# Stick-breaking attention loop: softplus on ScalarE, reordered three-engine pipeline, aliased hi/lo buffers

A Trainium2 kernel in raw Bass, reviewed for correctness before it was run.

## The reference

~~~python
import math
import jax, jax.numpy as jnp
from jax import lax
import numpy as np
D_MODEL = 1024
BATCH = 1
SEQ = 512
DEPTH = 1
CHUNK = 64
MEM_LEN = 256
HEAD_DIM = 64
SB_HEADS = 8
SB_WIDTH = SB_HEADS * HEAD_DIM
POOL_WINDOWS = (2, 4, 8, 16)
POOL_GROUPS = 4
POOL_GROUP_DIM = 64
POOL_WIDTH = POOL_GROUPS * POOL_GROUP_DIM
X_HEADS = 4
X_WIDTH = X_HEADS * HEAD_DIM
N_BRANCH = 3
IN_COLS = 3 * SB_WIDTH + POOL_WIDTH + X_WIDTH + N_BRANCH * D_MODEL
Q_BLOCK = 128
N_GROUPS = 4
EXPERTS_PER_GROUP = 4
N_EXPERTS = N_GROUPS * EXPERTS_PER_GROUP
TOP_K = 2
EXPERT_FF = 512
EPS = 1e-6
kernel_name = "stickbreak_pool_memxattn_hiermoe_trunk"
def rmsnorm(x, g):
    xf = x.astype(jnp.float32)
    y = xf * lax.rsqrt(jnp.mean(xf * xf, axis=-1, keepdims=True) + EPS)
    return (y * g.astype(jnp.float32)).astype(x.dtype)
def stick_breaking_attention(q, k, v):
    B, H, S, Dh = q.shape
    nb = S // Q_BLOCK
    scale = Dh ** -0.5
    qb = q.reshape(B, H, nb, Q_BLOCK, Dh).transpose(2, 0, 1, 3, 4)
    key_pos = jnp.arange(S)
    def block(args):
        qi, i = args
        z = jnp.einsum('bhqd,bhkd->bhqk', qi, k).astype(jnp.float32) * scale
        q_pos = i * Q_BLOCK + jnp.arange(Q_BLOCK)
        strict = key_pos[None, :] < q_pos[:, None]
        log_1m = jnp.where(strict, jax.nn.log_sigmoid(-z), 0.0)
        tail = lax.cumsum(log_1m, axis=3, reverse=True) - log_1m
        a = jnp.where(strict, jnp.exp(jax.nn.log_sigmoid(z) + tail), 0.0)
        return jnp.einsum('bhqk,bhkd->bhqd', a.astype(v.dtype), v)
    out = lax.map(block, (qb, jnp.arange(nb)))
    return out.transpose(1, 2, 0, 3, 4).reshape(B, H, S, Dh)
def multiscale_pool(u, w_pool, pool_scale):
    B, S, _ = u.shape
    ug = u.reshape(B, S, POOL_GROUPS, POOL_GROUP_DIM)
    pos = jnp.arange(1, S + 1, dtype=jnp.float32)
    outs = []
    for g, w in enumerate(POOL_WINDOWS):
        ch = ug[:, :, g].astype(jnp.float32)
        c = jnp.cumsum(ch, axis=1)
        c_lag = jnp.pad(c, ((0, 0), (w, 0), (0, 0)))[:, :S]
        mean = (c - c_lag) / jnp.minimum(pos, w)[None, :, None]
        outs.append(mean - ch)
    d = jnp.stack(outs, axis=2).astype(u.dtype)
    y = jnp.einsum('bsgc,gcd->bsgd', d, w_pool)
    return y.reshape(B, S, POOL_WIDTH) * pool_scale
def memory_cross_attention(qx, mem_n, w_kv_mem):
    B, S, _ = qx.shape
    M = mem_n.shape[1]
    q = qx.reshape(B, S, X_HEADS, HEAD_DIM)
    kv = mem_n @ w_kv_mem
    k = kv[..., :X_WIDTH].reshape(B, M, X_HEADS, HEAD_DIM)
    v = kv[..., X_WIDTH:].reshape(B, M, X_HEADS, HEAD_DIM)
    s = jnp.einsum('bqhd,bmhd->bhqm', q, k).astype(jnp.float32) * (HEAD_DIM ** -0.5)
    p = jax.nn.softmax(s, axis=-1).astype(v.dtype)
    o = jnp.einsum('bhqm,bmhd->bqhd', p, v)
    return o.reshape(B, S, X_WIDTH)
def hybrid_mixer(h, mem_n, w_in, w_pool, pool_scale, w_kv_mem, w_up_sb, w_up_pool, w_up_x, w_out):
    B, S, _ = h.shape
    z = h @ w_in
    o = 0
    q = z[..., o:o + SB_WIDTH]; o += SB_WIDTH
    k = z[..., o:o + SB_WIDTH]; o += SB_WIDTH
    v = z[..., o:o + SB_WIDTH]; o += SB_WIDTH
    u = z[..., o:o + POOL_WIDTH]; o += POOL_WIDTH
    qx = z[..., o:o + X_WIDTH]; o += X_WIDTH
    g = z[..., o:o + N_BRANCH * D_MODEL]
    def heads(t):
        return t.reshape(B, S, SB_HEADS, HEAD_DIM).transpose(0, 2, 1, 3)
    sb = stick_breaking_attention(heads(q), heads(k), heads(v))
    sb = sb.transpose(0, 2, 1, 3).reshape(B, S, SB_WIDTH)
    pl = multiscale_pool(u, w_pool, pool_scale)
    xa = memory_cross_attention(qx, mem_n, w_kv_mem)
    gates = jax.nn.sigmoid(g.astype(jnp.float32)).astype(h.dtype).reshape(B, S, N_BRANCH, D_MODEL)
    merged = (gates[:, :, 0] * (sb @ w_up_sb)
              + gates[:, :, 1] * (pl @ w_up_pool)
              + gates[:, :, 2] * (xa @ w_up_x))
    return merged @ w_out
def hierarchical_moe(h, w_group, b_group, w_router, b_router, w_gate, w_up, w_down):
    B, S, D = h.shape
    t = h.reshape(-1, D)
    T = t.shape[0]
    gl = (t @ w_group).astype(jnp.float32) + b_group.astype(jnp.float32)
    gp = jax.nn.softmax(gl, axis=-1)
    g_idx = jnp.argmax(gl, axis=-1)
    g_prob = jnp.take_along_axis(gp, g_idx[:, None], axis=1)[:, 0]
    el = ((t @ w_router).astype(jnp.float32) + b_router.astype(jnp.float32)).reshape(T, N_GROUPS, EXPERTS_PER_GROUP)
    el_sel = jnp.take_along_axis(el, g_idx[:, None, None], axis=1)[:, 0]
    top_v, top_i = lax.top_k(el_sel, TOP_K)
    wts = jax.nn.softmax(top_v, axis=-1) * g_prob[:, None]
    e_idx = g_idx[:, None] * EXPERTS_PER_GROUP + top_i
    gate = jnp.sum(jax.nn.one_hot(e_idx, N_EXPERTS, dtype=jnp.float32) * wts[..., None], axis=1)
    gate = gate.astype(t.dtype)
    out = jnp.zeros_like(t)
    for e in range(N_EXPERTS):
        a = jax.nn.silu(t @ w_gate[e]) * (t @ w_up[e])
        out = out + gate[:, e:e + 1] * (a @ w_down[e])
    return out.reshape(B, S, D)
def setup_inputs(seed: int = 0) -> dict:
    key = jax.random.key(seed)
    ks = jax.random.split(key, 24)
    f = jnp.float32
    L, D = DEPTH, D_MODEL
    def nrm(k, shape, fan_in):
        return jax.random.normal(k, shape, f) * (fan_in ** -0.5)
    def gain(k, shape):
        return 1.0 + 0.02 * jax.random.normal(k, shape, f)
    return {
        "x": jax.random.normal(ks[0], (BATCH, SEQ, D), f),
        "mem": jax.random.normal(ks[1], (BATCH, MEM_LEN, D), f),
        "norm_mix": gain(ks[2], (L, D)),
        "norm_mem": gain(ks[3], (L, D)),
        "w_in": nrm(ks[4], (L, D, IN_COLS), D),
        "w_pool": nrm(ks[5], (L, POOL_GROUPS, POOL_GROUP_DIM, POOL_GROUP_DIM), POOL_GROUP_DIM),
        "pool_scale": gain(ks[6], (L, POOL_WIDTH)),
        "w_kv_mem": nrm(ks[7], (L, D, 2 * X_WIDTH), D),
        "w_up_sb": nrm(ks[8], (L, SB_WIDTH, D), SB_WIDTH),
        "w_up_pool": nrm(ks[9], (L, POOL_WIDTH, D), POOL_WIDTH),
        "w_up_x": nrm(ks[10], (L, X_WIDTH, D), X_WIDTH),
        "w_out": nrm(ks[11], (L, D, D), D),
        "norm_ffn": gain(ks[12], (L, D)),
        "w_group": nrm(ks[13], (L, D, N_GROUPS), D),
        "b_group": 0.01 * jax.random.normal(ks[14], (L, N_GROUPS), f),
        "w_router": nrm(ks[15], (L, D, N_EXPERTS), D),
        "b_router": 0.01 * jax.random.normal(ks[16], (L, N_EXPERTS), f),
        "w_gate": nrm(ks[17], (L, N_EXPERTS, D, EXPERT_FF), D),
        "w_up": nrm(ks[18], (L, N_EXPERTS, D, EXPERT_FF), D),
        "w_down": nrm(ks[19], (L, N_EXPERTS, EXPERT_FF, D), EXPERT_FF),
        "norm_final": gain(ks[20], (D,)),
    }
def reference(x, mem, norm_mix, norm_mem, w_in, w_pool, pool_scale, w_kv_mem, w_up_sb, w_up_pool,
              w_up_x, w_out, norm_ffn, w_group, b_group, w_router, b_router, w_gate, w_up, w_down,
              norm_final):
    for l in range(DEPTH):
        h = rmsnorm(x, norm_mix[l])
        mem_n = rmsnorm(mem, norm_mem[l])
        x = x + hybrid_mixer(h, mem_n, w_in[l], w_pool[l], pool_scale[l], w_kv_mem[l],
                             w_up_sb[l], w_up_pool[l], w_up_x[l], w_out[l])
        h = rmsnorm(x, norm_ffn[l])
        x = x + hierarchical_moe(h, w_group[l], b_group[l], w_router[l], b_router[l],
                                 w_gate[l], w_up[l], w_down[l])
    return rmsnorm(x, norm_final)
_drawn_inputs = setup_inputs
def setup_inputs(seed=0):
    import zlib
    import numpy as np
    out = dict(_drawn_inputs(seed))
    spreads = {}
    factors = {'norm_mix': 2.848,
     'norm_mem': 8.0,
     'pool_scale': 11.289,
     'b_group': 35.248,
     'b_router': 52.688,
     'norm_final': 8.689,
     'norm_ffn': 8.0}
    for name, (base, spread) in spreads.items():
        noise = np.random.default_rng([zlib.crc32(name.encode()), seed]).standard_normal(out[name].shape)
        drawn = base * np.exp(spread * noise) if base else spread * noise
        out[name] = __import__('jax').numpy.asarray(drawn.astype(out[name].dtype))
    for name, factor in factors.items():
        out[name] = (out[name] * factor).astype(out[name].dtype)
    return out
~~~

## The kernel before

This version passed the check below.

Parts that the change does not touch are left out, as marked.

~~~python
from contextlib import ExitStack
import concourse.bass as bass
from concourse import mybir
F32 = mybir.dt.float32
F32R = mybir.dt.float32r
BF16 = mybir.dt.bfloat16
I32 = mybir.dt.int32
U32 = mybir.dt.uint32
ALU = mybir.AluOpType
ACT = mybir.ActivationFunctionType
AX_X = mybir.AxisListType.X
P = 128
EPS = 1e-6
BIG = 1e30
NEG = -float(2 ** 100)
D = 1024
S = 512
MEM = 256
DH = 64
HEADS = 8
XHEADS = 4
SBW = 512
PW = 256
XW = 256
NG, EPG, NE, FF = 4, 4, 16, 512
KD = D // P
TB = S // P
MB = MEM // P
COL_K, COL_V, COL_U, COL_QX, COL_G = 512, 1024, 1536, 1792, 2048
SCALE = DH ** -0.5
OVER = (2 * S - 1) // P
TILES = NE + OVER
SLOT_TILES = TILES + 1
NO_ROW = 4 * S
CW = 2048
SPLIT = 3
RAW = 3
RAW_MOE = 12
RAW_OVER = 6
IN_FLIGHT = 4
FULL = 64
C_KM, C_VM, C_QX, C_U, C_V, C_PAIR = 0, 1, 2, 3, 4, 6
C_MERGE = C_PAIR + HEADS // 2
PER_DP = 6
C_OUT = C_MERGE + PER_DP * (KD // 2)
C_MOE = C_OUT + 4
PER_E = 6
C_OVER = C_MOE + PER_E * NE
assert PER_DP % SPLIT == 0 and PER_E % SPLIT == 0 and RAW_MOE == 2 * PER_E and NE % 2 == 0
ZOFF = {0: 0, 1: 512, 3: 896, 2: 1024}
ZN = {sb: S - P * sb for sb in range(TB)}
ZW = 1280
# ... lines 53 to 61 left out
def build_trunk(nc, x, mem, norm_mix, norm_mem, w_in, w_pool, pool_scale, w_kv_mem, w_up_sb,
# ... lines 63 to 77 left out
    KB = 1024
# ... lines 79 to 128 left out
    v_lo = sb("v_lo", [P, TB, SBW], F32R, "m", 40 * KB)
    q_hi = sb("q_hi", [P, 2, S], F32R, "m", 48 * KB)
    q_lo = sb("q_lo", [P, 2, S], F32R, "m", 52 * KB)
    k_hi = sb("k_hi", [P, 2, S], F32R, "m", 56 * KB)
    k_lo = sb("k_lo", [P, 2, S], F32R, "m", 60 * KB)
    sbT_hi = sb("sbT_hi", [P, 4, S], F32R, "m", 64 * KB)
    sbT_lo = sb("sbT_lo", [P, 4, S], F32R, "m", 72 * KB)
    plT_hi = sb("plT_hi", [P, 2, S], F32R, "m", 80 * KB)
    plT_lo = sb("plT_lo", [P, 2, S], F32R, "m", 84 * KB)
    xaT_hi = sb("xaT_hi", [P, 2, S], F32R, "m", 88 * KB)
    xaT_lo = sb("xaT_lo", [P, 2, S], F32R, "m", 92 * KB)
    memT_hi = sb("memT_hi", [P, KD, MEM], F32R, "m", 64 * KB)
    memT_lo = sb("memT_lo", [P, KD, MEM], F32R, "m", 72 * KB)
    pT_hi = sb("pT_hi", [P, 4, S], F32R, "m", 64 * KB)
    pT_lo = sb("pT_lo", [P, 4, S], F32R, "m", 72 * KB)
    mgT_hi = sb("mgT_hi", [P, KD, S], F32R, "m", 32 * KB)
    mgT_lo = sb("mgT_lo", [P, KD, S], F32R, "m", 48 * KB)
    xn = sb("xn", [P, TB, D], F32, "t", 0)
    memn = sb("memn", [P, MB, D], F32, "t", 16 * KB)
    junk = sb("junk", [P, D], F32, "t", 24 * KB)
    qx_hi = sb("qx_hi", [P, 2, S], F32R, "t", 0)
    qx_lo = sb("qx_lo", [P, 2, S], F32R, "t", 4 * KB)
    km_hi = sb("km_hi", [P, 2, MEM], F32R, "t", 8 * KB)
    km_lo = sb("km_lo", [P, 2, MEM], F32R, "t", 10 * KB)
    vm_hi = sb("vm_hi", [P, MB, XW], F32R, "t", 12 * KB)
    vm_lo = sb("vm_lo", [P, MB, XW], F32R, "t", 14 * KB)
    U0 = 16
    pool_u = sb("pool_u", [P, 2, U0 + S], F32, "t", 16 * KB)
    pool_a = sb("pool_a", [P, 2, U0 + S], F32, "t", 16 * KB + 4224)
    pool_b = sb("pool_b", [P, 2, U0 + S], F32, "t", 16 * KB + 8448)
    probs = sb("probs", [P, 8, MEM], F32, "t", 16 * KB)
    soft = sb("soft", [P, ZW], F32, "t", 0)
    attn = sb("attn", [P, ZW], F32, "t", 5 * KB)
    soft_hi = sb("soft_hi", [P, ZW], F32R, "t", 10 * KB)
    soft_lo = sb("soft_lo", [P, ZW], F32R, "t", 15 * KB)
    attn_hi = sb("attn_hi", [P, ZW], F32R, "t", 20 * KB)
    attn_lo = sb("attn_lo", [P, ZW], F32R, "t", 25 * KB)
    sig = sb("sig", [P, 3, 2, S], F32, "t", 0)
    merged = sb("merged", [P, 2, S], F32, "t", 12 * KB)
    branch = sb("branch", [P, 2, S], F32, "t", 16 * KB)
    gffn_bc = sb("gffn_bc", [P, D], F32, "t", 24 * KB)
    x2 = sb("x2", [P, TB, D], F32, "m", 0)
    h2 = sb("h2", [P, TB, D], F32, "m", 16 * KB)
    h2T = sb("h2T", [P, TB, KD, P], F32, "t", 0)
    rt = [sb(f"rt{i}", [P, TB, NE], F32, "t", 16 * KB + 256 * i) for i in range(16)]
    onehot_b = sb("onehot_b", [P, TB, NE], BF16, "t", 20 * KB)
    cmp_t = sb("cmp_t", [P, OVER, NE], F32, "t", 21 * KB)
    picked = sb("picked", [P, 2, TB, NE], F32, "t", 22 * KB)
    picked_slot = sb("picked_slot", [P, 2, TB, NE], F32, "t", 22 * KB + 512)
    at_part = sb("at_part", [P, 2 * TB, P], F32, "m", 80 * KB)
    at_tile = sb("at_tile", [P, 2 * TB, SLOT_TILES], F32, "m", 84 * KB)
    ex_before = sb("ex_before", [P, NE, NE], F32, "m", 85 * KB)
    raw_moe = [raw_a[:, s, :] for s in range(RAW)] + [
        sb(f"raw{RAW + s}", [P, CW], F32, region, o * KB)[:, :] for s, (region, o) in enumerate((
            ("m", 32), ("m", 40), ("m", 48),
            ("m", 16), ("m", 24),
            ("m", 88),
            ("t", 0), ("t", 8),
# ... lines 187 to 200 left out
    ps = nc.alloc_psum_tensor("ps", [P, 8 * 512], F32)
    def bank(b, n=1):
        return ps[:, 512 * b:512 * (b + n)]
    h2_rows = nc.dram_tensor("h2_rows", [S, D], F32, kind="Internal").ap()
    y_rows = nc.dram_tensor("y_rows", [2 * S, D], F32, kind="Internal").ap()
    ctx = ExitStack()
    with ctx:
        sems = {}
        def sem(name):
            sems[name] = ctx.enter_context(nc.semaphore(name))
# ... lines 211 to 235 left out
        hT_l = sem("hT_l")
        proj_h = sem("proj_h")
        proj_l = sem("proj_l")
        pool_d = sem("pool_d")
        pool_ps = sem("pool_ps")
        pool_h = sem("pool_h")
        pool_l = sem("pool_l")
        q_ps = sem("q_ps")
        qk_h = sem("qk_h")
        qk_l = sem("qk_l")
        xs_ps = sem("xs_ps")
        xs_max = sem("xs_max")
        xs_exp = sem("xs_exp")
        xs_norm = sem("xs_norm")
        xt_ps = sem("xt_ps")
        xt_h = sem("xt_h")
        xt_l = sem("xt_l")
        xo_ps = sem("xo_ps")
        xo_h = sem("xo_h")
        xo_l = sem("xo_l")
        z_ps = sem("z_ps")
        z_abs = sem("z_abs")
        z_ln = sem("z_ln")
        z_soft = sem("z_soft")
        soft_h = sem("soft_h")
        soft_l = sem("soft_l")
        tail_ps = sem("tail_ps")
        a_exp = sem("a_exp")
        a_h = sem("a_h")
        a_l = sem("a_l")
        av_ps = sem("av_ps")
        av_h = sem("av_h")
        av_l = sem("av_l")
        g_sig = sem("g_sig")
        b_used = sem("b_used")
        b_add = sem("b_add")
        mg_ready = sem("mg_ready")
        mg_h = sem("mg_h")
        mg_l = sem("mg_l")
        xres_in = sem("xres_in")
        x2_half = sem("x2_half")
        x2_ready = sem("x2_ready")
        o_ps = sem("o_ps")
# ... lines 279 to 334 left out
        def upto(c, less=0):
            c0, i, per = c
            n = c0 + 1 - less
            return n if i is None else n + i * per
        def split_hi(act, c, width=CW):
            buf, full = raw_slot(c)
            act.wait_ge(full, raw_count(c))
            if c[0] >= SPLIT or c[1] is not None:
                act.wait_ge(chunk_used, upto(c, SPLIT))
            act.activation(ring_hi[:, c[0] % SPLIT, 0:width], buf[:, 0:width], ACT.Copy).then_inc(hi_ready, 1)
        def split_lo(dve, c, width=CW):
            buf, _ = raw_slot(c)
            s = c[0] % SPLIT
            dve.wait_ge(hi_ready, upto(c))
            dve.tensor_tensor(ring_lo[:, s, 0:width], buf[:, 0:width],
                              ring_hi[:, s, 0:width].bitcast(F32), ALU.subtract).then_inc(lo_ready, 1)
        def K(c0, i=None, per=0):
            return (c0, i, per)
        def after(eng, c):
            eng.wait_ge(chunk_used, upto(c))
        def width_of(c0):
            if C_MERGE <= c0 < C_OUT:
                return (CW, CW, CW, CW // 2, CW // 4, CW // 4)[(c0 - C_MERGE) % PER_DP]
            return CW
        def three(pe, out_ap, l_hi, l_lo, r_hi, r_lo, start, stop):
            pe.matmul(out_ap, l_hi, r_hi, start=start, stop=False, skip_group_check=True)
            pe.matmul(out_ap, l_hi, r_lo, start=False, stop=False, skip_group_check=True)
            return pe.matmul(out_ap, l_lo, r_hi, start=False, stop=stop, skip_group_check=True)
        @block.sync
        def _(sp):
# ... lines 365 to 368 left out
            def load(c, pieces):
                buf, full = raw_slot(c)
                for (a, b, shape), src in pieces:
                    dst = buf[:, a:b].rearrange("p (k n) -> p k n", k=shape)
                    sp.dma_start(dst, src).then_inc(full, FULL // len(pieces))
            def rows(w, k0, k1, c0, c1):
                return w[k0 * P:k1 * P, c0:c1].rearrange("(k p) n -> p k n", p=P)
            win = w_in[0]
# ... lines 377 to 388 left out
            for pr in range(HEADS // 2):
                sp.wait_ge(lo_ready, C_PAIR + pr - RAW + 1)
                load(K(C_PAIR + pr), [((0, 1024, KD), rows(win, 0, KD, pr * P, pr * P + P)),
                                      ((1024, 2048, KD), rows(win, 0, KD, COL_K + pr * P, COL_K + pr * P + P))])
# ... lines 393 to 472 left out
        def _(pool):
# ... lines 474 to 505 left out
            for g in range(4):
                lo = DH * (g % 2)
                pool.dma_start(wp[lo:lo + DH, g // 2, lo:lo + DH], w_pool[0, g]).then_inc(small_in, 16)
            pool.dma_start(wr[:, :, 0:NG], w_group[0].rearrange("(k p) n -> p k n", p=P)).then_inc(small_in, 16)
            pool.dma_start(wr[:, :, NG:NG + NE], w_router[0].rearrange("(k p) n -> p k n", p=P)).then_inc(small_in, 16)
# ... lines 511 to 525 left out
            def x_load(tile, b, n):
# ... lines 527 to 532 left out
                pool.indirect_dma_start(xe[b][:, :], None, h2_rows[:, :],
                                        bass.IndirectOffsetOnAxis(x_col[b][:, :].bitcast(U32), 0),
                                        bounds_check=S - 1, oob_is_err=False).then_inc(xe_in[b], 16)
            def y_store(tile, b, before):
                pool.wait_ge(y_a, tile + 1)
# ... lines 538 to 542 left out
                pool.indirect_dma_start(y_rows[:, :], bass.IndirectOffsetOnAxis(y_col[b][:, :].bitcast(U32), 0),
                                        ye[b][:, :], None, bounds_check=2 * S - 1, oob_is_err=False).then_inc(y_out[b], 16)
                if before is not None:
                    pool.wait_ge(y_out[1 - b], 16 * before)
# ... lines 547 to 575 left out
        def _(act):
# ... lines 577 to 593 left out
            split_hi(act, K(1))
            act.activation(negtri[:, :], tri_f[:, :], ACT.Copy).then_inc(consts_r, 1)
            act.activation(negones[:, :], ones_b[:, :], ACT.Copy, scale=-1.0).then_inc(consts_r, 1)
            act.activation(identb[:, :], ident[:, :], ACT.Copy).then_inc(consts_r, 1)
            act.wait_ge(gains_ready, 1)
            for b in range(4):
                act.wait_ge(memT_ps, b + 1)
                for k in (2 * b, 2 * b + 1):
                    act.activation(memT_hi[:, k, :], bank(b)[:, (k % 2) * MEM:(k % 2 + 1) * MEM], ACT.Copy,
                                   scale=gains[:, KD + k:KD + k + 1]).then_inc(memT_h, 1)
            for k in range(KD):
                act.wait_ge(hT_ps, k + 1)
                act.activation(hT_hi[:, k, :], bank(4 + k % 4), ACT.Copy,
                               scale=gains[:, k:k + 1]).then_inc(hT_h, 1)
            def proj_hi(n, ahead, dst, src):
                if ahead is not None:
                    split_hi(act, K(ahead))
                if dst is not None:
                    after(act, K((C_KM, C_VM, C_QX, C_U, C_V + 1)[n - 1]))
                    act.activation(dst, src, ACT.Copy).then_inc(proj_h, 1)
            proj_hi(1, C_KM + 2, km_hi[:, :, :], bank(0))
            proj_hi(2, C_VM + 2, vm_hi[:, :, :], bank(1))
# ... lines 616 to 618 left out
            split_hi(act, K(C_V + 3))
            def qk_hi(n, b):
                if n % 2:
                    after(act, K(C_PAIR + n // 2))
                else:
                    act.wait_ge(q_ps, n // 2 + 1)
                dst = (k_hi if n % 2 else q_hi)[:, n // 2 % 2, :]
                act.activation(dst, bank(b), ACT.Copy, scale=1.0 if n % 2 else SCALE).then_inc(qk_h, 1)
            def cross_exp(r):
                act.wait_ge(xs_max, r + 1)
# ... lines 629 to 636 left out
            def cross_t(r):
                act.wait_ge(xt_ps, r + 1)
                if r > 0:
                    act.wait_ge(xo_ps, r)
                act.activation(pT_hi[:, :, :], bank(4, 4), ACT.Copy).then_inc(xt_h, 1)
            def cross_o(r):
                act.wait_ge(xo_ps, r + 1)
                for h in range(2):
                    rows = slice(DH * h, DH * h + DH)
                    ins = act.activation(xaT_hi[rows, r, :], bank(h)[rows, :], ACT.Copy)
                ins.then_inc(xo_h, 1)
            act.wait_ge(pool_ps, 1)
            for c in range(2):
                act.activation(plT_hi[:, c, :], bank(c), ACT.Copy,
                               scale=gains[:, 2 * KD + c:2 * KD + c + 1]).then_inc(pool_h, 1)
            act.preload_act_table_set("natural_log_exp_and_others")
            cross_exp(0)
            split_hi(act, K(C_PAIR + 2))
            qk_hi(0, 2)
            qk_hi(1, 3)
            cross_t(0)
            split_hi(act, K(C_PAIR + 3))
            qk_hi(2, 2)
            qk_hi(3, 3)
            cross_o(0)
            cross_exp(1)
            cross_t(1)
            cross_o(1)
            for n in range(HEADS + 2):
                z = bank(3 * (n % 2), 3)[:, 0:ZW]
                z_last = bank(3 * ((n + 1) % 2), 3)[:, 0:ZW]
                if n < HEADS:
                    act.wait_ge(z_abs, n + 1)
                    act.activation(soft[:, :], soft[:, :], ACT.Exp, scale=-1.0).then_inc(act_c, 1)
                    act.wait_ge(act_c, n + 1)
                    act.activation(soft[:, :], soft[:, :], ACT.Ln, bias=1.0).then_inc(z_ln, 1)
                if 1 <= n <= HEADS:
                    act.wait_ge(tail_ps, n)
                    if n >= 2:
                        act.wait_ge(a_l, n - 1)
                    act.activation(attn[:, :], z_last, ACT.Exp).then_inc(a_exp, 1)
                if n < HEADS:
                    act.wait_ge(z_soft, n + 1)
                    act.activation(soft_hi[:, :], soft[:, :], ACT.Copy).then_inc(soft_h, 1)
                if n in (2, 4):
                    split_hi(act, K(C_MERGE + (n - 2) // 2))
                if n >= 2:
                    m = n - 2
                    rows = slice(DH * (m % 2), DH * (m % 2) + DH)
                    act.wait_ge(av_ps, m + 1)
                    act.activation(sbT_hi[rows, m // 2, :], bank(7)[rows, :], ACT.Copy).then_inc(av_h, 1)
                if 2 <= n < 6:
                    qk_hi(n + 2, 6)
            with act.Fori(0, KD // 2) as dp:
                for i in range(PER_DP):
                    split_hi(act, K(C_MERGE + i + 2, dp, PER_DP), width_of(C_MERGE + (i + 2) % PER_DP))
                    if i < 3:
                        after(act, K(C_MERGE + i, dp, PER_DP))
                        act.activation(sig[:, i, :, :], bank(2 * i, 2), ACT.Sigmoid).then_inc(g_sig, 1)
                act.wait_ge(mg_ready, dp + 1)
                act.activation(mgT_hi[:, bass.ds(dp * 2, 2), :], merged[:, :, :], ACT.Copy).then_inc(mg_h, 1)
            for i in range(3):
                split_hi(act, K(C_OUT + i + 2))
            for t in range(TB + 1):
                if t < TB:
                    act.wait_ge(x2_ready, t + 1)
                    act.wait_ge(ss_ready, MB + TB + t)
                    act.activation(junk2[:, :], x2[:, t, :], ACT.Square, accum_out=ss[:, 8 + t:9 + t]).then_inc(ss_ready, 1)
                    root(slice(8 + t, 9 + t), MB + TB + t + 1)
                if t >= 1:
                    act.wait_ge(h2T_ps, t)
                    act.activation(h2T[:, t - 1, 0:4, :], bank(2 * ((t - 1) % 2)), ACT.Copy).then_inc(h2T_a, 1)
            split_hi(act, K(C_MOE + 1))
            split_hi(act, K(C_MOE + 2))
            act.wait_ge(r_max, 1)
            act.activation(ex[:, :, 0:5], ex[:, :, 0:5], ACT.Exp).then_inc(r_exp, 1)
            def xe_hi(n):
                act.wait_ge(xe_ps, n)
                act.activation(xT_hi[:, :], bank(2, 2), ACT.Copy).then_inc(xe_h, 1)
            def silu(c):
                after(act, c)
                act.activation(silu_g[:, :], bank(0), ACT.Silu).then_inc(silu_ready, 1)
            def aT_h(n):
                act.wait_ge(at_ps, n)
                act.activation(aT_hi[:, :], bank(4), ACT.Copy).then_inc(at_h, 1)
            def y_half(c, b, free):
                after(act, c)
                act.wait_ge(ye_free, free)
                act.activation(ye[b][:, 0:512], bank(5), ACT.Copy).then_inc(y_a, 1)
            xe_hi(1)
            for i in range(4):
# ... lines 728 to 770 left out
        def _(pe):
# ... lines 772 to 832 left out
            def cross_scores(r):
# ... lines 834 to 836 left out
                else:
                    pe.wait_ge(xt_l, r)
                for h in range(2):
                    rows = slice(DH * h, DH * h + DH)
# ... lines 841 to 854 left out
            def cross_out(r):
                pe.wait_ge(xt_l, r + 1)
                pe.wait_ge(pool_l if r == 0 else xo_l, 2 if r == 0 else r)
                for h in range(2):
                    for m in range(MB):
                        ins = three(pe, bank(h), vm_hi[:, m, r * P:(r + 1) * P], vm_lo[:, m, r * P:(r + 1) * P],
                                    pT_hi[:, 2 * h + m, :], pT_lo[:, 2 * h + m, :], m == 0, m == MB - 1)
                ins.then_inc(xo_ps, 1)
            def project_qk(n, b):
                wh, wl = chunk(K(C_PAIR + n // 2))
                if n >= 4:
                    pe.wait_ge(z_ps, n - 2)
                proj(b, wh, wl, 1024 * (n % 2), P).then_inc(chunk_used if n % 2 else q_ps, 1)
            cross_scores(0)
            pe.wait_ge(pool_d, 2)
            pe.wait_ge(proj_l, 4)
            pe.wait_ge(small_in, 16 * 8)
            for c in range(2):
                ins = pe.matmul(bank(c), wp[:, c, :], pool_a[:, c, U0:], start=True, stop=True)
            ins.then_inc(pool_ps, 1)
            project_qk(0, 2)
            project_qk(1, 3)
            cross_transpose(0)
            pe.wait_ge(qk_l, 1)
            project_qk(2, 2)
            pe.wait_ge(qk_l, 2)
            project_qk(3, 3)
            cross_out(0)
            cross_scores(1)
            cross_transpose(1)
            cross_out(1)
            for n in range(HEADS + 2):
                if n < HEADS:
                    rows = slice(DH * (n % 2), DH * (n % 2) + DH)
                    z0 = 3 * (n % 2)
                    pe.wait_ge(qk_l, 2 * (n // 2) + 2)
                    if n == 0:
                        pe.wait_ge(xo_l, 2)
                    if n == 1:
                        pe.wait_ge(xt_l, 2)
                    if n >= 2:
                        pe.wait_ge(a_exp, n - 1)
                    for sbk in (0, 1, 3, 2):
                        keys = slice(sbk * P, sbk * P + P)
                        o, w = ZOFF[sbk], ZN[sbk]
                        first = sbk != 3
                        zz = bank(z0, 3)
                        three(pe, zz[:, o:o + w], k_hi[rows, n // 2 % 2, keys], k_lo[rows, n // 2 % 2, keys],
                              q_hi[rows, n // 2 % 2, sbk * P:], q_lo[rows, n // 2 % 2, sbk * P:], first, False)
                        ins = pe.matmul(zz[:, o:o + P], identb[:, :], negmask[:, :], start=False, stop=True,
                                        skip_group_check=True)
                    ins.then_inc(z_ps, 1)
                if n >= 2:
                    m = n - 2
                    pr = m // 2
                    pe.wait_ge(a_l, m + 1)
                    if m >= 1:
                        pe.wait_ge(av_l, m)
                    for sbk in range(TB):
                        o, w = ZOFF[sbk], ZN[sbk]
                        ins = three(pe, bank(7)[:, sbk * P:], v_hi[:, sbk, pr * P:(pr + 1) * P],
                                    v_lo[:, sbk, pr * P:(pr + 1) * P], attn_hi[:, o:o + w], attn_lo[:, o:o + w],
                                    sbk == 0, sbk == TB - 1)
                    ins.then_inc(av_ps, 1)
                if 1 <= n <= HEADS:
                    z0 = 3 * ((n - 1) % 2)
                    pe.wait_ge(soft_l, n)
                    zz = bank(z0, 3)
                    for sbk in range(TB):
                        for jb in range(sbk, TB):
                            o = ZOFF[sbk] + (jb - sbk) * P
                            j, w = ZOFF[jb], ZN[jb]
                            lhs = negtri if jb == sbk else negones
                            pe.matmul(zz[:, o:o + w], lhs[:, :], soft_hi[:, j:j + w], start=False, stop=False,
                                      skip_group_check=True)
                            ins = pe.matmul(zz[:, o:o + w], lhs[:, :], soft_lo[:, j:j + w], start=False,
                                            stop=jb == TB - 1, skip_group_check=True)
                    ins.then_inc(tail_ps, 1)
                if 2 <= n < 6:
                    if n >= 3:
                        pe.wait_ge(qk_l, n + 2)
                    project_qk(n + 2, 6)
            pe.wait_ge(av_l, HEADS)
            pe.wait_ge(xo_l, 2)
            pe.wait_ge(pool_l, 2)
            branches = ((sbT_hi, sbT_lo, 4), (plT_hi, plT_lo, 2), (xaT_hi, xaT_lo, 2))
            with pe.Fori(0, KD // 2) as dp:
                for g in range(3):
                    pe.wait_ge(b_used, dp * 3 + g + 1)
                    wh, wl = chunk(K(C_MERGE + g, dp, PER_DP))
                    proj(2 * g, wh, wl, 0, 256)
                    proj(2 * g + 1, wh, wl, P, 256).then_inc(chunk_used, 1)
                for j, (bh, bl, kk) in enumerate(branches):
                    pe.wait_ge(g_sig, dp * 3 + j + 1)
                    wh, wl = chunk(K(C_MERGE + 3 + j, dp, PER_DP))
                    for c in range(2):
                        for k in range(kk):
                            o = k * 256 + c * P
                            ins = three(pe, bank(2 * j + c), wh[:, o:o + P], wl[:, o:o + P], bh[:, k, :], bl[:, k, :],
                                        k == 0, k == kk - 1)
                    ins.then_inc(chunk_used, 1)
            pe.wait_ge(mg_l, KD // 2)
            pe.wait_ge(b_used, 3 + 3 * (KD // 2))
            for kh in range(2):
                wh, wl = chunk(K(C_OUT + kh))
                for kk in range(4):
                    for t in range(TB):
                        k = 4 * kh + kk
                        ins = three(pe, bank(t), mgT_hi[:, k, t * P:(t + 1) * P],
                                    mgT_lo[:, k, t * P:(t + 1) * P], wh[:, kk * 512:(kk + 1) * 512],
                                    wl[:, kk * 512:(kk + 1) * 512], k == 0, k == KD - 1)
# ... lines 966 to 1098 left out
        def _(dve):
# ... lines 1100 to 1124 left out
            for b in range(4):
                dve.wait_ge(memT_h, 2 * b + 2)
                for k in (2 * b, 2 * b + 1):
                    dve.scalar_tensor_tensor(memT_lo[:, k, :], bank(b)[:, (k % 2) * MEM:(k % 2 + 1) * MEM],
                                             gains[:, KD + k:KD + k + 1], memT_hi[:, k, :].bitcast(F32),
                                             ALU.mult, ALU.subtract).then_inc(memT_l, 1)
            for k in range(KD):
                dve.wait_ge(hT_h, k + 1)
                dve.scalar_tensor_tensor(hT_lo[:, k, :], bank(4 + k % 4), gains[:, k:k + 1],
                                         hT_hi[:, k, :].bitcast(F32), ALU.mult, ALU.subtract).then_inc(hT_l, 1)
            def less(dst, src, hi):
                return dve.tensor_tensor(dst, src, hi.bitcast(F32), ALU.subtract)
# ... lines 1137 to 1153 left out
            dve.wait_ge(pool_d, 1)
            def window(dst, src, rows, c, shift):
                link(dve.tensor_tensor(dst[rows, c, U0:], src[rows, c, U0:], src[rows, c, U0 - shift:U0 + S - shift], ALU.add))
            lo_r, hi_r, all_r = slice(0, DH), slice(DH, P), slice(0, P)
# ... lines 1158 to 1170 left out
            for c, r, w in sums:
                link(dve.tensor_tensor(pool_a[r, c, U0:U0 + 16], pool_a[r, c, U0:U0 + 16], inv_n[r, c, :], ALU.mult))
                link(dve.tensor_scalar(pool_a[r, c, U0 + 16:], pool_a[r, c, U0 + 16:], 1.0 / w, None, ALU.mult))
            dve.tensor_tensor(pool_a[:, :, U0:], pool_a[:, :, U0:], pool_u[:, :, U0:], ALU.subtract).then_inc(pool_d, 1)
            split_lo(dve, K(C_V + 2))
            dve.wait_ge(proj_h, 4)
            less(flat(v_lo[:, :, :]), bank(0, 4), flat(v_hi[:, :, :])).then_inc(proj_l, 1)
            split_lo(dve, K(C_V + 3))
            def qk_lo(n, b):
                dve.wait_ge(qk_h, n + 1)
                hi, lo = (k_hi, k_lo) if n % 2 else (q_hi, q_lo)
                dve.scalar_tensor_tensor(lo[:, n // 2 % 2, :], bank(b), 1.0 if n % 2 else SCALE,
                                         hi[:, n // 2 % 2, :].bitcast(F32), ALU.mult, ALU.subtract).then_inc(qk_l, 1)
            def cross_max(r):
                dve.wait_ge(xs_ps, r + 1)
# ... lines 1186 to 1193 left out
            def cross_t(r):
                dve.wait_ge(xt_h, r + 1)
                less(flat(pT_lo[:, :, :]), bank(4, 4), flat(pT_hi[:, :, :])).then_inc(xt_l, 1)
            def cross_o(r):
                dve.wait_ge(xo_h, r + 1)
                for h in range(2):
                    rows = slice(DH * h, DH * h + DH)
                    ins = less(xaT_lo[rows, r, :], bank(h)[rows, :], xaT_hi[rows, r, :])
                ins.then_inc(xo_l, 1)
            cross_max(0)
            dve.wait_ge(pool_h, 2)
            for c in range(2):
                dve.scalar_tensor_tensor(plT_lo[:, c, :], bank(c), gains[:, 2 * KD + c:2 * KD + c + 1],
                                         plT_hi[:, c, :].bitcast(F32), ALU.mult, ALU.subtract).then_inc(pool_l, 1)
            cross_norm(0)
            split_lo(dve, K(C_PAIR + 2))
            qk_lo(0, 2)
            qk_lo(1, 3)
            cross_t(0)
            split_lo(dve, K(C_PAIR + 3))
            qk_lo(2, 2)
            qk_lo(3, 3)
            cross_o(0)
            cross_max(1)
            cross_norm(1)
            cross_t(1)
            cross_o(1)
            for n in range(HEADS + 2):
                z = bank(3 * (n % 2), 3)[:, 0:ZW]
                if n < HEADS:
                    dve.wait_ge(z_ps, n + 1)
                    if n >= 1:
                        dve.wait_ge(soft_l, n)
                    dve.tensor_scalar(soft[:, :].bitcast(U32), z.bitcast(U32), 0x7FFFFFFF, None, ALU.bitwise_and).then_inc(z_abs, 1)
                    dve.wait_ge(z_ln, n + 1)
                    dve.scalar_tensor_tensor(soft[:, :], z, 0.0, soft[:, :], ALU.max, ALU.add).then_inc(z_soft, 1)
                    dve.wait_ge(soft_h, n + 1)
                    dve.tensor_tensor(soft_lo[:, :], soft[:, :], soft_hi[:, :].bitcast(F32), ALU.subtract).then_inc(soft_l, 1)
                if 1 <= n <= HEADS:
                    dve.wait_ge(a_exp, n)
                    if n >= 2:
                        dve.wait_ge(av_ps, n - 1)
                    dve.tensor_copy(attn_hi[:, :], attn[:, :]).then_inc(a_h, 1)
                    dve.wait_ge(a_h, n)
                    dve.tensor_tensor(attn_lo[:, :], attn[:, :], attn_hi[:, :].bitcast(F32), ALU.subtract).then_inc(a_l, 1)
                if n in (2, 4):
                    split_lo(dve, K(C_MERGE + (n - 2) // 2))
                if n >= 2:
                    m = n - 2
                    rows = slice(DH * (m % 2), DH * (m % 2) + DH)
                    dve.wait_ge(av_h, m + 1)
                    less(sbT_lo[rows, m // 2, :], bank(7)[rows, :], sbT_hi[rows, m // 2, :]).then_inc(av_l, 1)
                if 2 <= n < 6:
                    qk_lo(n + 2, 6)
            dve.wait_ge(av_ps, HEADS)
            dve.sem_inc(b_used, 3)
            two = lambda b: bank(b, 2).rearrange("p (c t) -> p c t", c=2)
            with dve.Fori(0, KD // 2) as dp:
                for i in range(PER_DP):
                    split_lo(dve, K(C_MERGE + i + 2, dp, PER_DP), width_of(C_MERGE + (i + 2) % PER_DP))
                    if i >= 3:
                        j = i - 3
                        after(dve, K(C_MERGE + i, dp, PER_DP))
                        if j == 2:
                            dve.wait_ge(b_add, dp + 1)
                        dst = merged if j == 0 else branch
                        dve.tensor_tensor(dst[:, :, :], two(2 * j), sig[:, j, :, :], ALU.mult).then_inc(b_used, 1)
                        if j > 0:
                            dve.wait_ge(b_used, dp * 3 + 3 + j + 1)
                        if j > 0:
                            dve.tensor_tensor(merged[:, :, :], merged[:, :, :], branch[:, :, :], ALU.add) \
                               .then_inc(b_add if j == 1 else mg_ready, 1)
                dve.wait_ge(mg_h, dp + 1)
                dve.tensor_tensor(mgT_lo[:, bass.ds(dp * 2, 2), :], merged[:, :, :],
                                  mgT_hi[:, bass.ds(dp * 2, 2), :].bitcast(F32), ALU.subtract).then_inc(mg_l, 1)
            split_lo(dve, K(C_OUT + 2))
            split_lo(dve, K(C_OUT + 3))
            link(dve.tensor_tensor(before[:, :, :], jm[:, :].unsqueeze(1).broadcast_to([P, NE, NE]),
                                   jm[:, :].unsqueeze(2).broadcast_to([P, NE, NE]), ALU.is_lt))
            link(dve.tensor_scalar(base_c[:, :], e128[:, :], -1.0, float((NE - 1) * P), ALU.mult, ALU.add))
            dve.wait_ge(xres_in, 16)
            after(dve, K(C_OUT + 1))
            dve.tensor_tensor(x2[:, :, 0:512], bank(0, 4).rearrange("p (t n) -> p t n", t=TB),
                              x2[:, :, 0:512], ALU.add).then_inc(x2_half, 1)
            split_lo(dve, K(C_MOE))
            dve.wait_ge(gffn_in, 16)
            dve.wait_ge(x2_half, 1)
            for t in range(TB + 1):
                if t < TB:
                    if t < TB - 1:
                        dve.wait_ge(o_ps, t + 1)
                    else:
                        after(dve, K(C_OUT + 3))
                    dve.tensor_tensor(x2[:, t, 512:1024], bank(4 + t), x2[:, t, 512:1024], ALU.add).then_inc(x2_ready, 1)
                if t >= 1:
                    dve.wait_ge(h2T_ps, t)
# ... lines 1290 to 1322 left out
            first_max(m2, elm, v2, lowest, tmp, NE)
            dve.tensor_tensor(onehot_b[:, :, :], m1, m2, ALU.add).then_inc(onehot_ready, 1)
            link(dve.tensor_tensor(ex[:, :, 0:NG], gl, row(gmax, NG), ALU.subtract))
            dve.tensor_tensor(ex[:, :, 4:5], v2[:, :].unsqueeze(2), v1[:, :].unsqueeze(2), ALU.subtract).then_inc(r_max, 1)
            rank = bank(5)[:, 0:TB * NE].rearrange("p (t e) -> p t e", t=TB)
            n_tok = bank(5)[:, TB * NE:(TB + 1) * NE]
# ... lines 1329 to 1378 left out
            def xe_lo(n):
                dve.wait_ge(xe_h, n)
                dve.tensor_tensor(xT_lo[:, :], bank(2, 2), xT_hi[:, :].bitcast(F32), ALU.subtract).then_inc(xe_l, 1)
            def gated(n):
                dve.wait_ge(silu_ready, n)
                dve.tensor_tensor(act_e[:, :], bank(1), silu_g[:, :], ALU.mult).then_inc(act_ready, 1)
            def aT_l(n):
                dve.wait_ge(at_h, n)
                dve.tensor_tensor(aT_lo[:, :], bank(4), aT_hi[:, :].bitcast(F32), ALU.subtract).then_inc(at_l, 1)
            def y_half(c, b, free):
                after(dve, c)
# ... lines 1390 to 1429 left out
            for t in range(TB + 1):
                if t < TB:
# ... lines 1432 to 1434 left out
                    dve.scalar_tensor_tensor(x2[:, t, :], y_in[:, t, 1, :], wts[:, 1, t:t + 1], x2[:, t, :],
                                             ALU.mult, ALU.add).then_inc(comb_ready, 1)
                if t >= 1:
                    u = t - 1
# ... lines 1439 to 1441 left out
_INS = ["x", "mem", "norm_mix", "norm_mem", "w_in", "w_pool", "pool_scale", "w_kv_mem", "w_up_sb", "w_up_pool",
        "w_up_x", "w_out", "norm_ffn", "w_group", "b_group", "w_router", "b_router", "w_gate", "w_up", "w_down",
        "norm_final"]
def kernel(**inputs):
# ... lines 1446 to 1450 left out
    for name in _INS:
        a = np.ascontiguousarray(inputs[name])
        arrays[f"in_{name}"] = a
        args.append(nc.dram_tensor(f"in_{name}", a.shape, mybir.dt.from_np(a.dtype), kind="ExternalInput").ap())
    args.append(nc.dram_tensor("out_0", (1, S, D), F32, kind="ExternalOutput").ap())
# ... lines 1456 to 1459 left out
~~~

## The change

The per-head attention chain is rescheduled so that TensorE, ScalarE and VectorE work on neighbouring heads at once. ScalarE now takes the absolute value itself, so the whole `Abs`, `Exp`, `Ln` chain runs ahead for head n+1 in `log_in`, and TensorE issues scores two heads ahead. To find room for a double-buffered `attn`, the low halves `soft_lo` and `attn_lo` are computed in place over `soft` and `attn`. The `sbT` evacuation, the q/k projections and the first merge splits move to new places in the loops.

~~~diff
--- before.py
+++ after.py
@@ -156,14 +156,15 @@
     pool_u = sb("pool_u", [P, 2, U0 + S], F32, "t", 16 * KB)
     pool_a = sb("pool_a", [P, 2, U0 + S], F32, "t", 16 * KB + 4224)
     pool_b = sb("pool_b", [P, 2, U0 + S], F32, "t", 16 * KB + 8448)
     probs = sb("probs", [P, 8, MEM], F32, "t", 16 * KB)
-    soft = sb("soft", [P, ZW], F32, "t", 0)
-    attn = sb("attn", [P, ZW], F32, "t", 5 * KB)
+    log_in = sb("log_in", [P, ZW], F32, "t", 0)
+    soft = sb("soft", [P, ZW], F32, "t", 5 * KB)
+    soft_lo = sb("soft_lo", [P, ZW], F32R, "t", 5 * KB)
     soft_hi = sb("soft_hi", [P, ZW], F32R, "t", 10 * KB)
-    soft_lo = sb("soft_lo", [P, ZW], F32R, "t", 15 * KB)
-    attn_hi = sb("attn_hi", [P, ZW], F32R, "t", 20 * KB)
-    attn_lo = sb("attn_lo", [P, ZW], F32R, "t", 25 * KB)
+    attn_hi = sb("attn_hi", [P, ZW], F32R, "t", 15 * KB)
+    attn = [sb(f"attn{b}", [P, ZW], F32, "t", (20 + 5 * b) * KB) for b in range(2)]
+    attn_lo = [sb(f"attn_lo{b}", [P, ZW], F32R, "t", (20 + 5 * b) * KB) for b in range(2)]
     sig = sb("sig", [P, 3, 2, S], F32, "t", 0)
     merged = sb("merged", [P, 2, S], F32, "t", 12 * KB)
     branch = sb("branch", [P, 2, S], F32, "t", 16 * KB)
     gffn_bc = sb("gffn_bc", [P, D], F32, "t", 24 * KB)
@@ -253,9 +254,8 @@
         xo_ps = sem("xo_ps")
         xo_h = sem("xo_h")
         xo_l = sem("xo_l")
         z_ps = sem("z_ps")
-        z_abs = sem("z_abs")
         z_ln = sem("z_ln")
         z_soft = sem("z_soft")
         soft_h = sem("soft_h")
         soft_l = sem("soft_l")
@@ -661,33 +661,40 @@
             cross_o(0)
             cross_exp(1)
             cross_t(1)
             cross_o(1)
-            for n in range(HEADS + 2):
-                z = bank(3 * (n % 2), 3)[:, 0:ZW]
-                z_last = bank(3 * ((n + 1) % 2), 3)[:, 0:ZW]
-                if n < HEADS:
-                    act.wait_ge(z_abs, n + 1)
-                    act.activation(soft[:, :], soft[:, :], ACT.Exp, scale=-1.0).then_inc(act_c, 1)
-                    act.wait_ge(act_c, n + 1)
-                    act.activation(soft[:, :], soft[:, :], ACT.Ln, bias=1.0).then_inc(z_ln, 1)
-                if 1 <= n <= HEADS:
-                    act.wait_ge(tail_ps, n)
-                    if n >= 2:
-                        act.wait_ge(a_l, n - 1)
-                    act.activation(attn[:, :], z_last, ACT.Exp).then_inc(a_exp, 1)
+            def scores(n):
+                return bank(3 * (n % 2), 3)[:, 0:ZW]
+            def logarithm(n):
+                act.wait_ge(z_ps, n + 1)
+                if n > 0:
+                    act.wait_ge(z_soft, n)
+                act.activation(log_in[:, :], scores(n), ACT.Abs).then_inc(act_c, 1)
+                act.wait_ge(act_c, 2 * n + 1)
+                act.activation(log_in[:, :], log_in[:, :], ACT.Exp, scale=-1.0).then_inc(act_c, 1)
+                act.wait_ge(act_c, 2 * n + 2)
+                act.activation(log_in[:, :], log_in[:, :], ACT.Ln, bias=1.0).then_inc(z_ln, 1)
+            logarithm(0)
+            for n in range(HEADS + 3):
+                if n >= 3:
+                    m = n - 3
+                    rows = slice(DH * (m % 2), DH * (m % 2) + DH)
+                    act.wait_ge(av_ps, m + 1)
+                    act.activation(sbT_hi[rows, m // 2, :], bank(7)[rows, :], ACT.Copy).then_inc(av_h, 1)
                 if n < HEADS:
                     act.wait_ge(z_soft, n + 1)
                     act.activation(soft_hi[:, :], soft[:, :], ACT.Copy).then_inc(soft_h, 1)
-                if n in (2, 4):
-                    split_hi(act, K(C_MERGE + (n - 2) // 2))
-                if n >= 2:
-                    m = n - 2
-                    rows = slice(DH * (m % 2), DH * (m % 2) + DH)
-                    act.wait_ge(av_ps, m + 1)
-                    act.activation(sbT_hi[rows, m // 2, :], bank(7)[rows, :], ACT.Copy).then_inc(av_h, 1)
-                if 2 <= n < 6:
-                    qk_hi(n + 2, 6)
+                if n + 1 < HEADS:
+                    logarithm(n + 1)
+                if 1 <= n <= 4:
+                    qk_hi(n + 3, 6)
+                if n < HEADS:
+                    act.wait_ge(tail_ps, n + 1)
+                    if n >= 2:
+                        act.wait_ge(av_ps, n - 1)
+                    act.activation(attn[n % 2][:, :], scores(n), ACT.Exp).then_inc(a_exp, 1)
+                if n in (5, 6):
+                    split_hi(act, K(C_MERGE + n - 5))
             with act.Fori(0, KD // 2) as dp:
                 for i in range(PER_DP):
                     split_hi(act, K(C_MERGE + i + 2, dp, PER_DP), width_of(C_MERGE + (i + 2) % PER_DP))
                     if i < 3:
@@ -882,59 +889,64 @@
             cross_out(0)
             cross_scores(1)
             cross_transpose(1)
             cross_out(1)
-            for n in range(HEADS + 2):
+            def scores(n):
+                rows = slice(DH * (n % 2), DH * (n % 2) + DH)
+                pe.wait_ge(qk_l, 2 * (n // 2) + 2)
+                if n == 0:
+                    pe.wait_ge(xo_l, 2)
+                if n == 1:
+                    pe.wait_ge(xt_l, 2)
+                if n >= 2:
+                    pe.wait_ge(a_exp, n - 1)
+                zz = bank(3 * (n % 2), 3)
+                for sbk in (0, 1, 3, 2):
+                    keys = slice(sbk * P, sbk * P + P)
+                    o, w = ZOFF[sbk], ZN[sbk]
+                    first = sbk != 3
+                    three(pe, zz[:, o:o + w], k_hi[rows, n // 2 % 2, keys], k_lo[rows, n // 2 % 2, keys],
+                          q_hi[rows, n // 2 % 2, sbk * P:], q_lo[rows, n // 2 % 2, sbk * P:], first, False)
+                    ins = pe.matmul(zz[:, o:o + P], identb[:, :], negmask[:, :], start=False, stop=True,
+                                    skip_group_check=True)
+                ins.then_inc(z_ps, 1)
+            def tails(n):
+                pe.wait_ge(soft_l, n + 1)
+                zz = bank(3 * (n % 2), 3)
+                for sbk in range(TB):
+                    for jb in range(sbk, TB):
+                        o = ZOFF[sbk] + (jb - sbk) * P
+                        j, w = ZOFF[jb], ZN[jb]
+                        lhs = negtri if jb == sbk else negones
+                        pe.matmul(zz[:, o:o + w], lhs[:, :], soft_hi[:, j:j + w], start=False, stop=False,
+                                  skip_group_check=True)
+                        ins = pe.matmul(zz[:, o:o + w], lhs[:, :], soft_lo[:, j:j + w], start=False,
+                                        stop=jb == TB - 1, skip_group_check=True)
+                ins.then_inc(tail_ps, 1)
+            def values(m):
+                pr = m // 2
+                pe.wait_ge(a_l, m + 1)
+                if m >= 1:
+                    pe.wait_ge(av_l, m)
+                for sbk in range(TB):
+                    o, w = ZOFF[sbk], ZN[sbk]
+                    ins = three(pe, bank(7)[:, sbk * P:], v_hi[:, sbk, pr * P:(pr + 1) * P],
+                                v_lo[:, sbk, pr * P:(pr + 1) * P], attn_hi[:, o:o + w], attn_lo[m % 2][:, o:o + w],
+                                sbk == 0, sbk == TB - 1)
+                ins.then_inc(av_ps, 1)
+            scores(0)
+            scores(1)
+            for n in range(HEADS + 1):
                 if n < HEADS:
-                    rows = slice(DH * (n % 2), DH * (n % 2) + DH)
-                    z0 = 3 * (n % 2)
-                    pe.wait_ge(qk_l, 2 * (n // 2) + 2)
-                    if n == 0:
-                        pe.wait_ge(xo_l, 2)
-                    if n == 1:
-                        pe.wait_ge(xt_l, 2)
-                    if n >= 2:
-                        pe.wait_ge(a_exp, n - 1)
-                    for sbk in (0, 1, 3, 2):
-                        keys = slice(sbk * P, sbk * P + P)
-                        o, w = ZOFF[sbk], ZN[sbk]
-                        first = sbk != 3
-                        zz = bank(z0, 3)
-                        three(pe, zz[:, o:o + w], k_hi[rows, n // 2 % 2, keys], k_lo[rows, n // 2 % 2, keys],
-                              q_hi[rows, n // 2 % 2, sbk * P:], q_lo[rows, n // 2 % 2, sbk * P:], first, False)
-                        ins = pe.matmul(zz[:, o:o + P], identb[:, :], negmask[:, :], start=False, stop=True,
-                                        skip_group_check=True)
-                    ins.then_inc(z_ps, 1)
-                if n >= 2:
-                    m = n - 2
-                    pr = m // 2
-                    pe.wait_ge(a_l, m + 1)
-                    if m >= 1:
-                        pe.wait_ge(av_l, m)
-                    for sbk in range(TB):
-                        o, w = ZOFF[sbk], ZN[sbk]
-                        ins = three(pe, bank(7)[:, sbk * P:], v_hi[:, sbk, pr * P:(pr + 1) * P],
-                                    v_lo[:, sbk, pr * P:(pr + 1) * P], attn_hi[:, o:o + w], attn_lo[:, o:o + w],
-                                    sbk == 0, sbk == TB - 1)
-                    ins.then_inc(av_ps, 1)
-                if 1 <= n <= HEADS:
-                    z0 = 3 * ((n - 1) % 2)
-                    pe.wait_ge(soft_l, n)
-                    zz = bank(z0, 3)
-                    for sbk in range(TB):
-                        for jb in range(sbk, TB):
-                            o = ZOFF[sbk] + (jb - sbk) * P
-                            j, w = ZOFF[jb], ZN[jb]
-                            lhs = negtri if jb == sbk else negones
-                            pe.matmul(zz[:, o:o + w], lhs[:, :], soft_hi[:, j:j + w], start=False, stop=False,
-                                      skip_group_check=True)
-                            ins = pe.matmul(zz[:, o:o + w], lhs[:, :], soft_lo[:, j:j + w], start=False,
-                                            stop=jb == TB - 1, skip_group_check=True)
-                    ins.then_inc(tail_ps, 1)
-                if 2 <= n < 6:
-                    if n >= 3:
-                        pe.wait_ge(qk_l, n + 2)
-                    project_qk(n + 2, 6)
+                    tails(n)
+                if n + 2 < HEADS:
+                    scores(n + 2)
+                if n < 4:
+                    if n >= 1:
+                        pe.wait_ge(qk_l, n + 4)
+                    project_qk(n + 4, 6)
+                if n >= 1:
+                    values(n - 1)
             pe.wait_ge(av_l, HEADS)
             pe.wait_ge(xo_l, 2)
             pe.wait_ge(pool_l, 2)
             branches = ((sbT_hi, sbT_lo, 4), (plT_hi, plT_lo, 2), (xaT_hi, xaT_lo, 2))
@@ -1217,35 +1229,36 @@
             cross_max(1)
             cross_norm(1)
             cross_t(1)
             cross_o(1)
-            for n in range(HEADS + 2):
-                z = bank(3 * (n % 2), 3)[:, 0:ZW]
+            for n in range(HEADS + 3):
                 if n < HEADS:
-                    dve.wait_ge(z_ps, n + 1)
+                    dve.wait_ge(z_ln, n + 1)
                     if n >= 1:
-                        dve.wait_ge(soft_l, n)
-                    dve.tensor_scalar(soft[:, :].bitcast(U32), z.bitcast(U32), 0x7FFFFFFF, None, ALU.bitwise_and).then_inc(z_abs, 1)
-                    dve.wait_ge(z_ln, n + 1)
-                    dve.scalar_tensor_tensor(soft[:, :], z, 0.0, soft[:, :], ALU.max, ALU.add).then_inc(z_soft, 1)
-                    dve.wait_ge(soft_h, n + 1)
-                    dve.tensor_tensor(soft_lo[:, :], soft[:, :], soft_hi[:, :].bitcast(F32), ALU.subtract).then_inc(soft_l, 1)
-                if 1 <= n <= HEADS:
-                    dve.wait_ge(a_exp, n)
-                    if n >= 2:
-                        dve.wait_ge(av_ps, n - 1)
-                    dve.tensor_copy(attn_hi[:, :], attn[:, :]).then_inc(a_h, 1)
-                    dve.wait_ge(a_h, n)
-                    dve.tensor_tensor(attn_lo[:, :], attn[:, :], attn_hi[:, :].bitcast(F32), ALU.subtract).then_inc(a_l, 1)
-                if n in (2, 4):
-                    split_lo(dve, K(C_MERGE + (n - 2) // 2))
-                if n >= 2:
-                    m = n - 2
+                        dve.wait_ge(tail_ps, n)
+                    dve.scalar_tensor_tensor(soft[:, :], bank(3 * (n % 2), 3)[:, 0:ZW], 0.0, log_in[:, :],
+                                             ALU.max, ALU.add).then_inc(z_soft, 1)
+                if n >= 3:
+                    m = n - 3
                     rows = slice(DH * (m % 2), DH * (m % 2) + DH)
                     dve.wait_ge(av_h, m + 1)
                     less(sbT_lo[rows, m // 2, :], bank(7)[rows, :], sbT_hi[rows, m // 2, :]).then_inc(av_l, 1)
-                if 2 <= n < 6:
-                    qk_lo(n + 2, 6)
+                if n < HEADS:
+                    dve.wait_ge(soft_h, n + 1)
+                    dve.tensor_tensor(soft_lo[:, :], soft[:, :], soft_hi[:, :].bitcast(F32), ALU.subtract).then_inc(soft_l, 1)
+                if 1 <= n <= 4:
+                    qk_lo(n + 3, 6)
+                if 1 <= n <= HEADS:
+                    m = n - 1
+                    dve.wait_ge(a_exp, m + 1)
+                    if m >= 1:
+                        dve.wait_ge(av_ps, m)
+                    dve.tensor_copy(attn_hi[:, :], attn[m % 2][:, :]).then_inc(a_h, 1)
+                    dve.wait_ge(a_h, m + 1)
+                    dve.tensor_tensor(attn_lo[m % 2][:, :], attn[m % 2][:, :], attn_hi[:, :].bitcast(F32),
+                                      ALU.subtract).then_inc(a_l, 1)
+                if n in (5, 6):
+                    split_lo(dve, K(C_MERGE + n - 5))
             dve.wait_ge(av_ps, HEADS)
             dve.sem_inc(b_used, 3)
             two = lambda b: bank(b, 2).rearrange("p (c t) -> p c t", c=2)
             with dve.Fori(0, KD // 2) as dp:
~~~

## The check

The check is the build for the chip, then a run in the instruction-level simulator with its race detector on. The run must end, and the outputs must be finite and agree with the reference within bounds. The ways it can end:

A. it passes
B. a data race: two accesses to the same memory (SBUF, PSUM or DRAM) that nothing orders, a PSUM bank conflict among them
C. a semaphore race: a wait that different increments can meet, or an increment or clear that is not ordered with a wait and can change what the wait sees
D. deadlock or hang: instructions wait on each other for ever, whether the build finds the cycle, the simulator stops, or the run times out
E. NaN or inf turns up in an output or on the way
F. wrong values: finite, but they differ from the reference by more than the check allows
G. a read of memory that was never written or still holds another tile's data, or an access out of bounds
H. the build refuses the kernel: no space, an operand or instruction that the hardware rules do not allow, or a check of the builder such as low-precision accumulation
I. the chip stops the program with an error

## The review, before the run

Short names for head n: S scores, L logarithm, M softplus, T tails, E final exp, A hi/lo split, V values, O evacuation.

**Deadlock.** The orders are as follows.
- PE: S0 S1, then T0 S2 P4, T1 S3 P5 V0, T2 S4 P6 V1, T3 S5 P7 V2, T4 S6 V3, T5 S7 V4, T6 V5, T7 V6, V7.
- ACT: L0, then per trip O(n-3), soft_hi(n), L(n+1), qk_hi(n+3), E(n).
- DVE: per trip M(n), O_lo(n-3), soft_lo(n), qk_lo(n+3), A(n-1).

Trip 2 is the tightest. S4 needs `qk_l` >= 6, from qk_lo(5), which DVE runs before A1. It also needs `a_exp` >= 3, that is E2, which needs T2 (just issued) and `av_ps` >= 1 (V0, issued in trip 1). V1 needs `av_l` >= 1. DVE reaches that in trip 3 after M3, whose `z_ln` >= 4 and `tail_ps` >= 3 are already available, and after O0, which ACT runs directly after E2.

The same pattern closes through trip 7. At the end, V7 needs `av_l` >= 7 from DVE trip 9, fed by ACT O6, which needs V6. There is no cycle.

**In-place `soft`/`soft_lo`.** M(n) overwrites bytes that T(n-1) reads, and `dve.wait_ge(tail_ps, n)` orders that. ACT's read of `soft` ends before the in-place subtract through `soft_h`. `soft_hi` is rewritten only after M(n), so also after T(n-1).

**`attn` pair.** E(n) waits `av_ps` >= n-1, so V(n-2) has finished with the aliased `attn_lo[n % 2]`. E1 writes the other slot and needs no such wait. `attn_hi` has one copy, and A(m) waits `av_ps` >= m, so V(m-1) has read it. The in-place subtract waits on `a_h`.

**`log_in`.** L(n) waits `z_soft` >= n, which orders its write after M(n-1)'s read. `act_c` rises by two per head. The waits 2n+1 and 2n+2 match `Abs` and `Exp` exactly, and `Ln` increments `z_ln` instead. The old wait n+1 shows the count was zero on entry. A later user of `act_c` in unseen lines would see 16 instead of 8, but the code shown has none.

**Score banks.** These are 0–2 and 3–5 by parity. `Abs` reads after `z_ps`, M after `z_ln`, T writes after `soft_l`, E reads after `tail_ps`, and S(n+2) waits `a_exp` >= n+1. Every pair on one bank is chained. At the start, `xo_l` >= 2 implies qk_lo(2) and qk_lo(3) have left banks 2 and 3, and `xt_l` >= 2 frees banks 4–7.

**Written bits.** Between S(n) and T(n) PE writes only the other parity's banks, 6 and 7, so the `start=False` tails still accumulate onto the scores. The order (0, 1, 3, 2), with no start flag on block 3, is kept. The skill's PSUM page confines a start clear to its own bank.

**Banks 6 and 7.** P5 to P7 wait `qk_l` >= 5, 6, 7. V(m) waits `av_l` >= m, and DVE reads bank 7 only after `av_h`.

**q/k slots.** qk_hi(4) overwrites slot 0 after P4, which waits `z_ps` >= 2, so S0 and S1 are finished. P6 waits `z_ps` >= 4, which covers S2 and S3 on slot 1.

**Chunk ring.** Chunks 10 and 11 split on trips 5 and 6 on both engines and need `chunk_used` >= 8 and 9. P5 in PE trip 1 already supplies 9. Increment order on `hi_ready` and `lo_ready` is unchanged.

**Layout.** The region still ends at 30 KB. Earlier tenants (`qx`, `km`, `vm`, `probs`, `pool_a`) are read by PE before S0. `sig`, `merged` and `branch` follow V7. The `gffn_bc` load is not visible, but its old overlap already required waiting for V7.

**Values.** Softplus is still max(z,0)+ln(1+exp(-|z|)). Masked -2^100 gives exp 0 and ln 1 = 0. All 1280 columns are written. The skill's ScalarE page lists abs among the functions in every table set. The low tensors are still written through F32R views before matmul reads them.

**Least trust.** The in-place aliases deserve the least trust, followed by unseen users of `act_c`.

A 90%, B 4%, C 1%, D 1.5%, E 0.5%, F 1%, G 0.5%, H 1%, I 0.5%.

Forecast: A.

## The result

The version passed the check.

## Why

The pass says that the run ended, the race detector found nothing and the values were in bounds. The account below comes from reading the code. No variant with a line removed is shown, so each broken form is not run.

**`soft` and `soft_lo` on one address.** TensorE now reads the same bytes that the next softplus writes. VectorE waits `dve.wait_ge(tail_ps, n)` before it writes head n, so the tails of head n-1 have ended. The old guard `dve.wait_ge(soft_l, n)` ordered the write only after VectorE's own subtract. Kept alone, it would let softplus overwrite `soft_lo` under the tail matmuls: a race (not run). Within a head, `dve.wait_ge(soft_h, n + 1)` puts the in-place subtract after ScalarE has read `soft`. `soft_hi` needs no direct wait on the tails, because its writer waits `z_soft`, which already follows `tail_ps`.

**`attn` and `attn_lo` in two slots.** Before head n's final exp, ScalarE waits `act.wait_ge(av_ps, n - 1)` for n >= 2. The value matmuls of head m give `av_ps` = m+1, so this covers head n-2, the last user of slot n % 2. The old `act.wait_ge(a_l, n - 1)` by itself would show only that the low half had been written, not that TensorE had read it (not run). The wait `act.wait_ge(tail_ps, n + 1)` just before also follows that read, because TensorE issues values(n-2) before tails(n) and its matmuls complete in program order. `attn_hi` still has one copy. VectorE writes it for head m after `dve.wait_ge(av_ps, m)`, hence after the value matmuls of head m-1.

**`log_in`.** Three ScalarE instructions write it: `Abs` from the score banks, then `Exp` and `Ln` in place. `act_c` rises by two per head, and the waits are `2 * n + 1` and `2 * n + 2`. The old `n + 1` would be met at n = 1 by head 0's two increments, leaving `Exp` unordered after `Abs` (not run). `act.wait_ge(z_soft, n)` keeps `Abs` behind VectorE's last read.

**Score banks.** Heads alternate between banks 0–2 and 3–5. `pe.wait_ge(a_exp, n - 1)` makes scores of head n wait until the final exp of head n-2 has read the same banks. Scores two heads ahead go to the other parity from the scores and tails in between, so the tails find their written bits set.

**Progress.** In TensorE trip 2 the order is tails(2), scores(4), project_qk(6), values(1).
- scores(4) needs `qk_l` >= 6, which VectorE gives in its trip 2 before the split of head 1. It also needs `a_exp` >= 3, which ScalarE gives at the end of its trip 2, after tails(2) and values(0). values(0) was issued in TensorE trip 1.
- values(1) needs `av_l` >= 1, which VectorE gives in its trip 3. That needs ScalarE's evacuation of head 0, which follows the final exp of head 2 directly.

In this trip each wait depends on no TensorE work that stands later in TensorE's order. If `values(n - 1)` stood before `tails(n)`, trip 2 would run values(1) first. Its `av_l` >= 1 needs `av_h` from ScalarE's trip 3, behind head 2's final exp, which needs tails(2), behind values(1): a deadlock (not run).

**Projections and merge chunks.** The waits `qk_l` >= n + 4 for n = 1 to 3 free bank 6 each time. Chunks 10 and 11 need `chunk_used` >= 8 and 9, and project_qk(5) in TensorE trip 1 brings it to 9. Both splitting engines keep the same chunk order.

**Not settled.** The lines that load `gffn_bc`, and any later user of `act_c`, are left out. The pass indicates that they fit, but does not show how. Nothing shows whether the new order is faster.

## On a chip

The pass leaves open the numerical error of the `Abs`, `Exp`, `Ln` chain on a chip. The Trainium skill's "ScalarE: Activation LUTs" gives measured `exp` errors up to 165 ULP and says that a function missing from the active set yields wrong values without a fault, though it lists abs in every set and exp and ln in the set that the code preloads. Nothing shown tells how closely the simulator models those tables.

## The review in hindsight

The forecast was right. The deciding steps were to ask, for each new alias, who reads the bytes last, and to find a wait on that reader: "M(n) overwrites bytes that T(n-1) reads, and `dve.wait_ge(tail_ps, n)` orders that", and the `av_ps` count for the two `attn` slots.

Writing out the three engine orders and working trip 2 with real semaphore values closed the deadlock question for that trip; the review argued the later trips and the end more briefly. The counts there agree with the code: `qk_l` >= 6, `a_exp` >= 3, `av_ps` >= 1 and `av_l` >= 1.

The review also saw that `act_c` ends at 16 instead of 8 and marked later users as unseen rather than safe. That was the right treatment of omitted lines.

## What to carry to other kernels

When an in-place result takes over its input's buffer, the last reader of those bytes can change, so check that the next write is ordered after the new last reader, here through `tail_ps` and `av_ps`, and that an old wait which is dropped guarded nothing else. When an engine issues more increments per trip, recompute every wait on that semaphore, starting with trips 0 and 1. When phases are reordered across engines, list each engine's order and walk the trips with actual semaphore values, the first, the tightest and the last among them.
